# A change to a kernel

A Trainium2 kernel in Tile. Each change is traced through the code before it is run; then its result is given, and at the end why.

## The inputs

From the reference program:

~~~python
D_MODEL = 2048
BATCH = 1
SEQ = 256
DEPTH = 1
HEAD_DIM = 128
N_HEADS_A = 8
D_A = N_HEADS_A * HEAD_DIM
DILATION_PATTERNS = ((128, 1), (512, 4), (2048, 16))
N_BUCKETS = 32
MAX_DISTANCE = 2048
CHUNK = 128
N_GROUPS_B = 8
D_GROUP_B = 128
D_B = N_GROUPS_B * D_GROUP_B
D_FF = 4 * D_MODEL
D_IN = 3 * D_A + 2 * D_B + 2 * D_MODEL
SPLITS = tuple(np.cumsum([D_A, D_A, D_A, D_B, D_B, D_MODEL]).tolist())
ALPHA = (2 * DEPTH) ** 0.25
BETA = (8 * DEPTH) ** -0.25
LN_EPS = 1e-5
NEG_INF = -1e30
kernel_name = "hybrid_dilated_attn_gmlp_block"
_first_inputs = setup_inputs
_narrow_inputs = setup_inputs
~~~

The reference program's inputs, by name, type and shape:

~~~text
x: float32 [1, 256, 2048]
w_in: float32 [1, 2048, 9216]
rel_bias: float32 [32, 8]
ln_v_gain: float32 [1, 1024]
ln_v_bias: float32 [1, 1024]
w_spatial: float32 [1, 8, 128, 128]
b_spatial: float32 [1, 8, 128]
w_proj_a: float32 [1, 1024, 2048]
w_proj_b: float32 [1, 1024, 2048]
w_out: float32 [1, 2048, 2048]
ln1_gain: float32 [1, 2048]
ln1_bias: float32 [1, 2048]
w_ff1: float32 [1, 2048, 8192]
b_ff1: float32 [1, 8192]
w_ff2: float32 [1, 8192, 2048]
b_ff2: float32 [1, 2048]
ln2_gain: float32 [1, 2048]
ln2_bias: float32 [1, 2048]
~~~

## The kernel

This version passes the check below.

~~~python
import math
from contextlib import ExitStack
import numpy as np
import concourse.bass as bass
import concourse.tile as tile
from concourse import mybir
from concourse.masks import make_identity
from concourse._compat import with_exitstack
F32 = mybir.dt.float32
F32R = mybir.dt.float32r
I32 = mybir.dt.int32
AF = mybir.ActivationFunctionType
ALU = mybir.AluOpType
AX = mybir.AxisListType
P = 128
S = 256
NT = S // P
D = 2048
H = 8
DH = 128
DA = H * DH
G = 8
DB = G * 128
FF = 4 * D
CW = 512
KC = 4
KH = 2
NRAW = 3
RING = tuple(f"R{i}" for i in range(6))
LOOK = len(RING) - 1
NCT = CW // P
WARM = (256, 256, 256, 128)
EARLY = 3
NBUCKET = 32
MAXDIST = 2048
ALPHA = 2.0 ** 0.25
EPS = 1e-5
NEG = -1e30
SCALE = DH ** -0.5
PATTERNS = ((128, 1), (512, 4), (2048, 16))
MAGIC = 0x5F3759DF
def shape_constants():
    m = np.arange(384)
    n = 255 - m
    nf = np.maximum(n, 1).astype(np.float32)
    ex = NBUCKET // 2
    large = ex + (np.log(nf / np.float32(ex)) / np.float32(math.log(MAXDIST / ex))
                  * np.float32(NBUCKET - ex)).astype(np.int32)
    bucket = np.where(n < ex, np.maximum(n, 0), np.minimum(large, NBUCKET - 1))
    def count(k):
        return sum(((k >= 0) & (k % d == 0) & (k <= w)).astype(np.float32) for w, d in PATTERNS)
    oh = np.zeros((P, 384), np.float32)
    oh[bucket, 383 - m] = 1.0
    oh[NBUCKET, 383 - m] = np.where(count(n) > 0, 0.0, NEG)
    mult = count(128 + np.arange(P)[:, None] - np.arange(256)[None, :])
    return oh, mult.astype(np.float32)
@with_exitstack
def block_kernel(ctx: ExitStack, tc: tile.TileContext, xT, x, w_in, rel_bias, lnv_g, lnv_b, wsT, b_sp,
                 w_pa, w_pb, w_out, ln1_g, ln1_b, ln1_gT, ln1_bT, w_ff1, b_ff1, w_ff2, b_ff2, ln2_g, ln2_b,
                 c_oh, c_mult, out):
    nc = tc.nc
    big = ctx.enter_context(tc.tile_pool(name="big", bufs=1))
    raws = ctx.enter_context(tc.tile_pool(name="raws", bufs=NRAW))
    work = ctx.enter_context(tc.tile_pool(name="work", bufs=2))
    small = ctx.enter_context(tc.tile_pool(name="small", bufs=2))
    dram = ctx.enter_context(tc.tile_pool(name="dram", bufs=1, space=bass.MemoryType.DRAM))
    ps = ctx.enter_context(tc.tile_pool(name="ps", bufs=6, space=bass.MemoryType.PSUM))
    psx = ctx.enter_context(tc.tile_pool(name="psx", bufs=2, space=bass.MemoryType.PSUM))
    ctx.enter_context(tc.manual_schedule())
    def f32(ap):
        return ap.bitcast(F32)
    def bcast(src, n, off=0):
        return bass.AP(tensor=src.tensor, offset=src.offset + off, ap=[[0, P], [1, n]])
    def hilo(hi, lo, src):
        nc.scalar.activation(hi, src, AF.Copy)
        nc.vector.tensor_tensor(lo, src, f32(hi), op=ALU.subtract)
    chunks, pieces, steps = [], [], []
    raw_t, load_with, split_with, load_post = {}, {}, {}, {}
    free = []
    state = dict(split=0)
    class Group:
        def __init__(self, src, col, nk, act, mode, evac, row=0, tags=(), early=None, after=None):
            self.src, self.col, self.nk, self.act, self.mode, self.evac = src, col, nk, act, mode, evac
            self.row, self.tags, self.early, self.after = row, tags, early, after
            self.p = {}
    def add_pieces(g, sizes=None, cs=None):
        out = []
        for c in cs or range(g.nk // KC):
            r0 = g.row + c * KC * P
            chunks.append(g.src[r0:r0 + KC * P, g.col:g.col + CW].rearrange("(k p) n -> p k n", p=P))
            k0 = 0
            for n in (sizes or {}).get(c, (KH,) * (KC // KH)):
                out.append(len(pieces))
                pieces.append(dict(g=g, chunk=len(chunks) - 1, k0=k0, k=c * KC + k0, n=n, last=k0 + n == KC, uses=0))
                k0 += n
        return out
    def add_step(piece, part, first=False, last=False):
        pieces[piece]["uses"] += 1
        steps.append((piece, part, first, last))
        return len(steps) - 1
    def add_group(g, sizes=None):
        hs = add_pieces(g, sizes)
        for h in hs:
            add_step(h, "all", h == hs[0], h == hs[-1])
    def issue_load(j):
        if j >= len(chunks):
            return
        raw_t[j] = raws.tile([P, KC, CW], F32, name="raw")
        parts = [(h["k0"], h["n"]) for h in pieces if h["chunk"] == j] if j < 4 else [(0, KC)]
        for k0, n in parts:
            nc.sync.dma_start(raw_t[j][:, k0:k0 + n, :], chunks[j][:, k0:k0 + n, :])
            if j in load_with:
                load_with[j](k0, n)
    lows = []
    def emit_low(h):
        sl = raw_t[h["chunk"]][:, h["k0"]:h["k0"] + h["n"], :]
        nc.vector.tensor_tensor(h["lo"], sl, f32(h["hi"]), op=ALU.subtract)
        if h["last"]:
            issue_load(h["chunk"] + NRAW)
            for f in load_post.pop(h["chunk"], []):
                f()
    def emit_lows(n):
        for _ in range(n):
            emit_low(lows.pop(0))
    def emit_splits():
        while state["split"] < len(pieces):
            h = pieces[state["split"]]
            early = h["g"].early
            if lows and early is None:
                return
            tags = h["g"].tags
            tag = next((t for t in free if t in tags), None) or next((t for t in free if t in RING), None)
            if tag is None:
                return
            free.remove(tag)
            if h["chunk"] in split_with:
                split_with[h["chunk"]](h["k0"], h["n"])
            n = h["n"]
            t = big.tile([P, 2, KH, CW], F32R, name="w2", tag=tag)
            h["tag"], h["hi"], h["lo"] = tag, t[:, 0, :n, :], t[:, 1, :n, :]
            sl = raw_t[h["chunk"]][:, h["k0"]:h["k0"] + n, :]
            nc.scalar.activation(h["hi"], sl, AF.Copy)
            state["split"] += 1
            if early is not None and h["k"] >= early * KH:
                lows.append(h)
            else:
                emit_low(h)
    def bank(g, i):
        if i not in g.p:
            g.p[i] = ps.tile([P, CW], F32, name="mm")
        return g.p[i]
    def run_step(s):
        piece, part, first, last = steps[s]
        h = pieces[piece]
        g, n, k0 = h["g"], h["n"], h["k"]
        hi, lo = h["hi"], h["lo"]
        if g.mode == "as":
            toks = range(NT) if part == "all" else [part]
            if n == 1:
                ps_ = [bank(g, i) for i in toks]
                av = g.act(k0)
                a = [[av[:, e * S + i * P:e * S + (i + 1) * P] for e in range(2)] for i in toks]
                for i in toks:
                    nc.tensor.matmul(ps_[i], a[i][0], hi[:, 0], start=first, stop=False)
                    nc.tensor.matmul(ps_[i], a[i][1], hi[:, 0], start=False, stop=False)
                for i in toks:
                    nc.tensor.matmul(ps_[i], a[i][0], lo[:, 0], start=False, stop=False)
            for i in toks if n > 1 else ():
                t, cs = (i[0], slice(i[1] * S, (i[1] + 1) * S)) if isinstance(i, tuple) else (i, slice(0, CW))
                p = bank(g, i)[:, cs]
                for kk in range(n):
                    av = g.act(k0 + kk)
                    ah, al = av[:, t * P:(t + 1) * P], av[:, S + t * P:S + (t + 1) * P]
                    nc.tensor.matmul(p, ah, hi[:, kk, cs], start=first and kk == 0, stop=False)
                    nc.tensor.matmul(p, ah, lo[:, kk, cs], start=False, stop=False)
                    nc.tensor.matmul(p, al, hi[:, kk, cs], start=False, stop=last and kk == n - 1)
        else:
            toks = {"lo01": (0, 1), "lo23": (2, 3)}.get(part, range(NCT))
            for ot in toks:
                p = bank(g, ot)
                ws_ = slice(ot * P, (ot + 1) * P)
                for kk in range(n):
                    av = g.act(k0 + kk)
                    st, en = first and kk == 0, last and kk == n - 1
                    if part == "all":
                        nc.tensor.matmul(p, hi[:, kk, ws_], av, start=st, stop=False)
                    if part in ("all", "lo01", "lo23"):
                        nc.tensor.matmul(p[:, :S], lo[:, kk, ws_], av[:, :S], start=False, stop=en)
                    if part in (0, 1):
                        ts = slice(part * P, (part + 1) * P)
                        nc.tensor.matmul(p.rearrange("p (a t) -> p a t", a=2)[:, :, ts], hi[:, kk, ws_],
                                         av.rearrange("p (a t) -> p a t", a=2)[:, :, ts], start=st, stop=False)
        h["uses"] -= 1
        if h["uses"] == 0:
            free.append(h["tag"])
        if last:
            for i in toks:
                g.evac(i, g.p.pop(i))
            if g.after and not g.p:
                g.after()
    later, rounds = [], []
    def halves(p, bias=None):
        t = work.tile([P, S], F32, name="half", tag="half", bufs=3)
        if bias is None:
            nc.scalar.activation(t, p[:, S:], AF.Copy)
        else:
            nc.scalar.activation(t, p[:, S:], AF.Identity, bias=bias)
        s = work.tile([P, S], F32, name="sum", tag="sum", bufs=7)
        nc.vector.tensor_tensor(s, p[:, :S], t, op=ALU.add)
        return s
    def quads(name, tags):
        return [big.tile([P, 4, 2 * S], F32R, name=f"{name}{i}", tag=t) for i, t in enumerate(tags)]
    xs = quads("xs", [f"S1{i}" for i in range(4)])
    qT = big.tile([P, H, S], F32, name="qT", tag="A0")
    kT = big.tile([P, H, S], F32, name="kT", tag="A1")
    vN = big.tile([P, NT, DA], F32, name="vN", tag="A2")
    Bt = big.tile([P, H, S], F32, name="Bt", tag="A3")
    attnT = quads("attnT", ["A4", "A5"])
    vb = big.tile([P, NT, DB], F32, name="vb", tag="S5")
    lnv = big.tile([P, 2, DB], F32, name="lnv", tag="S6")
    wb = big.tile([P, 2, G, P], F32, name="wb", tag="W")
    ws, bsp = wb[:, 0], wb[:, 1]
    mult = big.tile([P, S], F32, name="mult")
    ident = big.tile([P, P], F32, name="ident")
    bff1 = big.tile([P, FF // P], F32, name="bff1")
    gb1 = big.tile([P, 2, D // P], F32, name="gb1")
    c15 = big.tile([P, 1], F32, name="c15")
    tiles = {}
    def bias_rows():
        rb = work.tile([P, P], F32, name="rb", tag="pt")
        oh = work.tile([P, 384], F32, name="oh", tag="e")
        nc.gpsimd.memset(rb, 0.0)
        nc.gpsimd.memset(rb[NBUCKET:NBUCKET + 1, :H], 1.0)
        nc.sync.dma_start(rb[:NBUCKET, :H], rel_bias)
        nc.sync.dma_start(oh, c_oh)
        tiles["rb"], tiles["oh"] = rb, oh
    def bias_toeplitz():
        pr = psx.tile([P, CW], F32, name="aux")
        nc.tensor.matmul(pr[:, :384], tiles["rb"], tiles["oh"], start=True, stop=True)
        rows = work.tile([H, 384], F32, name="rows", tag="s")
        nc.scalar.activation(rows, pr[:H, :384], AF.Copy)
        scr = dram.tile([H, 384], F32, name="scr")
        nc.gpsimd.dma_start(scr, rows)
        base = scr[:, :]
        nc.gpsimd.dma_start(Bt, bass.AP(tensor=base.tensor, offset=base.offset + 1,
                                        ap=[[1, P], [384, H], [1, S]]))
    att = {}
    def attn_scores(h):
        p = psx.tile([P, CW], F32, name="aux")
        nc.tensor.matmul(p[:, :P], qT[:, h, :P], kT[:, h, :P], start=True, stop=True)
        nc.tensor.matmul(p[:, P:P + S], qT[:, h, P:], kT[:, h, :], start=True, stop=True)
        s = work.tile([P, P + S], F32, name="s", tag="s")
        ng = small.tile([P, NT], F32, name="ng")
        den = small.tile([P, NT], F32, name="den")
        for t, (sl, bt) in enumerate(((slice(0, P), Bt[:, h, P - 1::-1]), (slice(P, P + S), Bt[:, h, ::-1]))):
            nc.vector.scalar_tensor_tensor(s[:, sl], p[:, sl], SCALE, bt, op0=ALU.mult, op1=ALU.add)
            nc.vector.tensor_reduce(ng[:, t:t + 1], s[:, sl], axis=AX.X, op=ALU.max, negate=True)
        e = work.tile([P, P + S], F32, name="e", tag="e")
        for t, (sl, mu) in enumerate(((slice(0, P), mult[:, P:]), (slice(P, P + S), mult))):
            nc.scalar.activation(e[:, sl], s[:, sl], AF.Exp, bias=ng[:, t:t + 1])
            nc.vector.scalar_tensor_tensor(s[:, sl], e[:, sl], 1.0, mu, op0=ALU.mult, op1=ALU.mult,
                                           accum_out=den[:, t:t + 1])
        rec = small.tile([P, NT], F32, name="rec")
        nc.vector.reciprocal(rec, den)
        for t, sl in enumerate((slice(0, P), slice(P, P + S))):
            nc.vector.tensor_scalar(e[:, sl], s[:, sl], rec[:, t:t + 1], None, op0=ALU.mult)
        att[h] = e
    def attn_transpose(h):
        e = att[h]
        p = psx.tile([P, CW], F32, name="aux")
        for c in range(3):
            nc.tensor.transpose(p[:, c * P:(c + 1) * P], e[:, c * P:(c + 1) * P], ident)
        pt = work.tile([P, P + S], F32, name="pt", tag="pt")
        nc.scalar.activation(pt, p[:, :P + S], AF.Copy)
        att[h] = pt
    def attn_values(h):
        pt = att.pop(h)
        p = psx.tile([P, CW], F32, name="aux")
        nc.tensor.matmul(p[:, :S], vN[:, 0, h * DH:(h + 1) * DH], pt[:, :S], start=True, stop=False)
        nc.tensor.matmul(p[:, P:S], vN[:, 1, h * DH:(h + 1) * DH], pt[:, S:], start=False, stop=True)
        d = attnT[h // 4][:, h % 4, :]
        hilo(d[:, :S], d[:, S:], p[:, :S])
    def rsqrt(var, n):
        v = small.tile([P, n], F32, name="rv")
        hv = small.tile([P, n], F32, name="rh")
        y = small.tile([P, n], F32, name="ry")
        t = small.tile([P, n], F32, name="rt")
        nc.vector.tensor_scalar(v, var, EPS, None, op0=ALU.add)
        nc.vector.tensor_scalar(hv, var, EPS, -0.5, op0=ALU.add, op1=ALU.mult)
        nc.vector.tensor_scalar(y.bitcast(I32), v.bitcast(I32), -0.5, float(MAGIC), op0=ALU.mult, op1=ALU.add)
        for _ in range(3):
            if n == 1:
                nc.vector.scalar_tensor_tensor(t, y, hv, y, op0=ALU.mult, op1=ALU.mult)
            else:
                nc.vector.tensor_tensor(t, y, y, op=ALU.mult)
                nc.vector.tensor_tensor(t, t, hv, op=ALU.mult)
            nc.vector.scalar_tensor_tensor(y, t, 1.5, y, op0=ALU.add, op1=ALU.mult)
        return y
    def rsqrt_act(var):
        v, hv, y, t = (small.tile([P, 1], F32, name=n) for n in ("rv", "rh", "ry", "rt"))
        nc.vector.tensor_scalar(v, var, EPS, None, op0=ALU.add)
        nc.vector.tensor_scalar(hv, var, EPS, -0.5, op0=ALU.add, op1=ALU.mult)
        nc.vector.tensor_scalar(y.bitcast(I32), v.bitcast(I32), -0.5, float(MAGIC), op0=ALU.mult, op1=ALU.add)
        for _ in range(3):
            nc.scalar.activation(t, y, AF.Copy, scale=hv)
            nc.scalar.activation(t, t, AF.Identity, scale=y, bias=c15)
            nc.scalar.activation(y, y, AF.Copy, scale=t)
        return y
    def ln_stats(t):
        mv = small.tile([P, 2], F32, name="mv", bufs=4)
        nc.vector.bn_aggr(mv, tiles["st"][:, t, :, :].rearrange("p a b -> p (a b)"))
        tiles["mv", t], tiles["r", t] = mv, rsqrt(mv[:, 1:2], 1)
    def ln_v_stats():
        st = tiles["vst"]
        mv = small.tile([P, NT, 2], F32, name="mvv")
        for t in range(NT):
            nc.vector.bn_aggr(mv[:, t, :], st[:, t, :, :].rearrange("p a b -> p (a b)"))
        tiles["vmv"], tiles["vr"] = mv, rsqrt(mv[:, :, 1], NT)
    def ln_v(t, c):
        mv, r = tiles["vmv"], tiles["vr"]
        sl = slice(c * CW, (c + 1) * CW)
        nc.vector.scalar_tensor_tensor(vb[:, t, sl], vb[:, t, sl], mv[:, t, 0:1], lnv[:, 0, sl],
                                       op0=ALU.subtract, op1=ALU.mult)
        nc.vector.scalar_tensor_tensor(vb[:, t, sl], vb[:, t, sl], r[:, t:t + 1], lnv[:, 1, sl],
                                       op0=ALU.mult, op1=ALU.add)
    def gmlp(g):
        uT = tiles["uT"]
        if g == 0:
            tiles["gmlpT"] = quads("gmlpT", ["S40", "S41"])
        p = psx.tile([P, CW], F32, name="aux")
        for c in range(NT):
            nc.tensor.matmul(p[:, c * P:(c + 1) * P], vb[:, c, g * P:(g + 1) * P], ws[:, g, :],
                             start=True, stop=True)
        z = work.tile([P, NT, P], F32, name="z", tag="half", bufs=3)
        nc.vector.tensor_tensor(z, p[:, :S].rearrange("p (c i) -> p c i", c=NT),
                                bsp[:, g:g + 1, :].to_broadcast([P, NT, P]), op=ALU.add)
        zz = work.tile([P, S], F32, name="zz", tag="sum", bufs=7)
        nc.vector.tensor_tensor(zz, z.rearrange("p c i -> p (c i)"), uT[:, g, :], op=ALU.mult)
        d = tiles["gmlpT"][g // 4][:, g % 4, :]
        rounds.append((hilo, d[:, :S], d[:, S:], zz))
    def ev_qk(dst, base):
        def ev(ot, p):
            t = work.tile([P, S], F32, name="half", tag="half", bufs=3)
            nc.scalar.activation(t, p[:, S:], AF.Copy)
            nc.vector.tensor_tensor(dst[:, base + ot, :], p[:, :S], t, op=ALU.add)
        return ev
    def ev_v(base):
        def ev(ot, p):
            nc.scalar.activation(vN[:, ot, base:base + CW], p, AF.Copy)
        return ev
    def ev_vb(c):
        def ev(ot, p):
            if c == 0 and ot == 0:
                tiles["vst"] = small.tile([P, NT, 2, 6], F32, name="vst", bufs=1)
            d = vb[:, ot, c * CW:(c + 1) * CW]
            nc.scalar.activation(d, p, AF.Gelu_apprx_tanh)
            nc.vector.bn_stats(tiles["vst"][:, ot, c, :], d)
        return ev
    def ev_u(base):
        def fin(ot, s):
            if base + ot == 0:
                tiles["uT"] = big.tile([P, G, S], F32, name="uT", tag="S6")
            nc.scalar.activation(tiles["uT"][:, base + ot, :], s, AF.Gelu_apprx_tanh)
        def ev(ot, p):
            later.append((fin, ot, halves(p)))
        return ev
    def ev_gate(w, g):
        def fin(ot, s):
            if w == 0 and ot == 0:
                tiles["G", g] = big.tile([P, 2, NCT, S], F32, name="gate", tag=f"A{g}")
            nc.scalar.activation(tiles["G", g][:, w, ot, :], s, AF.Sigmoid)
        def ev(ot, p):
            later.append((fin, ot, halves(p)))
        return ev
    def ev_ya(g):
        def fin(ot, s):
            gt = tiles["G", g]
            nc.vector.tensor_tensor(gt[:, 0, ot, :], gt[:, 0, ot, :], s, op=ALU.mult)
        def ev(ot, p):
            later.append((fin, ot, halves(p)))
        return ev
    def ev_yb(g):
        def fin(ot, s):
            if g == 0 and ot == 0:
                tiles["merged"] = quads("merged", [f"S1{i}" for i in range(4)])
            gt, d = tiles["G", g], tiles["merged"][g][:, ot, :]
            nc.vector.tensor_tensor(s, s, gt[:, 1, ot, :], op=ALU.mult)
            nc.vector.tensor_tensor(s, s, gt[:, 0, ot, :], op=ALU.add)
            rounds.append((hilo, d[:, :S], d[:, S:], s))
        def ev(ot, p):
            later.append((fin, ot, halves(p)))
        return ev
    def start_residual():
        for t in range(NT):
            tiles["y", t] = big.tile([P, D], F32, name="y", tag=f"S4{t}")
            nc.gpsimd.dma_start(tiles["y", t], x[t * P:(t + 1) * P, :])
        tiles["st"] = small.tile([P, NT, 4, 6], F32, name="st")
    def ev_out(c):
        def ev(t, p):
            y = tiles["y", t][:, c * CW:(c + 1) * CW]
            nc.vector.scalar_tensor_tensor(y, y, ALPHA, p, op0=ALU.mult, op1=ALU.add)
            nc.vector.bn_stats(tiles["st"][:, t, c, :], y)
            if c == 3:
                ln_stats(t)
                for k in range(4 if t == 0 else 1):
                    normalise(t, k)
        return ev
    def normalise(t, c):
        z = tiles["y", t][:, c * CW:(c + 1) * CW]
        if t == 0 or c == 0:
            nc.vector.tensor_scalar(z, z, tiles["mv", t][:, 0:1], tiles["r", t], op0=ALU.subtract, op1=ALU.mult)
            if t == 1:
                neg = tiles["neg", t] = small.tile([P, 1], F32, name="neg")
                nc.vector.scalar_tensor_tensor(neg, tiles["mv", t][:, 0:1], -1.0, tiles["r", t],
                                               op0=ALU.mult, op1=ALU.mult)
        else:
            nc.scalar.activation(z, z, AF.Identity, bias=tiles["neg", t], scale=tiles["r", t])
    def ln1_part(t, c):
        if t == 0 and c == 0:
            tiles["hT"] = quads("hT", ["S5", "A4", "A5", "W"])
        p = psx.tile([P, CW], F32, name="aux")
        for kk in range(4):
            k = c * 4 + kk
            nc.tensor.transpose(p[:, kk * P:(kk + 1) * P], tiles["y", t][:, k * P:(k + 1) * P], ident)
        if c < 3 and t == 1:
            normalise(t, c + 1)
        for e in range(2):
            hf = work.tile([P, 2, P], F32, name="hf", tag="se"[e])
            for kk in range(2):
                k = c * 4 + 2 * e + kk
                src, gn, bn = p[:, (2 * e + kk) * P:(2 * e + kk + 1) * P], gb1[:, 0, k:k + 1], gb1[:, 1, k:k + 1]
                if e:
                    nc.vector.tensor_scalar(hf[:, kk, :], src, gn, bn, op0=ALU.mult, op1=ALU.add)
                else:
                    nc.scalar.activation(hf[:, kk, :], src, AF.Identity, bias=bn, scale=gn)
            d = tiles["hT"][c][:, 2 * e:2 * e + 2, :]
            hi, lo = d[:, :, t * P:(t + 1) * P], d[:, :, S + t * P:S + (t + 1) * P]
            if e:
                nc.vector.tensor_copy(hi, hf)
            else:
                nc.scalar.activation(hi, hf, AF.Copy)
            nc.vector.tensor_tensor(lo, hf, f32(hi), op=ALU.subtract)
    def load_wide(key, src, tag):
        tiles[key] = big.tile([P, D], F32, name="wide", tag=tag)
        nc.sync.dma_start(tiles[key], bcast(src, D))
    def residual2(c, part):
        sl = slice(c * CW, (c + 1) * CW)
        bb = tiles["b_ff2"][:, sl]
        if part == 0:
            nc.vector.scalar_tensor_tensor(bb, tiles["ln1_b"][:, sl], ALPHA, bb, op0=ALU.mult, op1=ALU.add)
        else:
            y = tiles["y", part - 1][:, sl]
            nc.vector.scalar_tensor_tensor(y, y, ALPHA, tiles["ln1_g"][:, sl], op0=ALU.mult, op1=ALU.mult)
            nc.vector.tensor_tensor(y, y, bb, op=ALU.add)
    def ev_ff1(f):
        def fin(ot, s):
            if ot == 0:
                tiles["a", f] = big.tile([P, NCT, 2 * S], F32R, name="a", tag=f"A{f % 4}")
            a = tiles["a", f]
            q = work.tile([P, S], F32, name="sq", tag="sum", bufs=7)
            nc.vector.scalar_tensor_tensor(q, s, 0.0, s, op0=ALU.max, op1=ALU.mult)
            rounds.append((hilo, a[:, ot, :S], a[:, ot, S:], q))
        def ev(ot, p):
            k = f * NCT + ot
            later.append((fin, ot, halves(p, bff1[:, k:k + 1])))
        return ev
    NB = FF // 1024
    LATE = ("A4", "A5", "W", "S10", "S11", "S12")
    def ev_ff2(blk, c):
        def ev(i, p):
            t, half = i if isinstance(i, tuple) else (i, None)
            y = tiles["y", t][:, c * CW:(c + 1) * CW]
            if blk == NB - 1 and c == 0:
                tiles["st2", t] = small.tile([P, 8, 6], F32, name="st2")
            if half is None:
                nc.vector.tensor_tensor(y, y, p, op=ALU.add)
            else:
                ys = y[:, half * S:(half + 1) * S]
                nc.vector.tensor_tensor(ys, ys, p[:, half * S:(half + 1) * S], op=ALU.add)
            if blk == NB - 1:
                for e in range(2) if half is None else (half,):
                    nc.vector.bn_stats(tiles["st2", t][:, 2 * c + e, :], y[:, e * S:(e + 1) * S])
                if c == 3 and half in (None, 1):
                    (ln2_last if t == NT - 1 else ln2_stats)(t)
        return ev
    def ln2_stats(t):
        mv = small.tile([P, 2], F32, name="mv", bufs=4)
        nc.vector.bn_aggr(mv, tiles["st2", t].rearrange("p a b -> p (a b)"))
        tiles["mv2", t], tiles["r2", t] = mv, rsqrt(mv[:, 1:2], 1)
    def ln2_scale(t, c):
        sl = slice(c * CW, (c + 1) * CW)
        z = tiles["y", t][:, sl]
        nc.vector.scalar_tensor_tensor(z, z, tiles["mv2", t][:, 0:1], tiles["ln2_g"][:, sl],
                                       op0=ALU.subtract, op1=ALU.mult)
    def ln2_shift(t, c, parts=1):
        w = CW // parts
        for k in range(parts):
            sl = slice(c * CW + k * w, c * CW + (k + 1) * w)
            z = tiles["y", t][:, sl]
            nc.vector.scalar_tensor_tensor(z, z, tiles["r2", t], tiles["ln2_b"][:, sl], op0=ALU.mult, op1=ALU.add)
            nc.sync.dma_start(out[t * P:(t + 1) * P, sl], z)
    def ln2_block(t, c):
        ln2_scale(t, c)
        ln2_shift(t, c)
    def ln2_last(t):
        mv = small.tile([P, 2], F32, name="mv", bufs=4)
        nc.vector.bn_aggr(mv, tiles["st2", t].rearrange("p a b -> p (a b)"))
        tiles["mv2", t] = mv
        r = tiles["r2", t] = rsqrt_act(mv[:, 1:2])
        pb = {}
        for c in (3,):
            pb[c] = psx.tile([P, CW], F32, name="aux")
            nc.tensor.matmul(pb[c], ident, tiles["ln2_b"][:, c * CW:(c + 1) * CW], start=True, stop=False)
        warm = ps.tile([P, CW], F32, name="mm")
        for _ in range(3):
            nc.tensor.matmul(warm, ident, tiles["ln2_b"][:, :CW], start=True, stop=True)
        for c in (3, 2, 0, 1):
            ln2_scale(t, c)
        dg = work.tile([P, P], F32, name="dg", tag="half", bufs=3)
        nc.scalar.activation(dg, ident, AF.Copy, scale=r)
        for c in (3,):
            sl = slice(c * CW, (c + 1) * CW)
            z = tiles["y", t][:, sl]
            nc.tensor.matmul(pb[c], dg, z, start=False, stop=True)
            nc.scalar.activation(z, pb[c], AF.Copy)
            nc.scalar.dma_start(out[t * P:(t + 1) * P, sl], z)
        ln2_shift(t, 2)
        ln2_shift(t, 0)
        ln2_shift(t, 1, 2)
    def quad(key):
        return lambda k: tiles[key][k // 4][:, k % 4, :]
    tiles["xs"], tiles["attnT"] = xs, attnT
    actx = quad("xs")
    side = {}
    def at(s, f, *a):
        side.setdefault(s, []).append((f, a))
    o_q, o_k, o_v = 0, DA, 2 * DA
    o_u, o_vb, o_ga, o_gb = 3 * DA, 3 * DA + DB, 3 * DA + 2 * DB, 3 * DA + 2 * DB + D
    gs = [Group(w_in, o_v + i * CW, 16, actx, "as", ev_v(i * CW)) for i in range(2)]
    for c in range(4):
        for g in gs:
            hs = add_pieces(g, {0: (1,) * KC} if g is gs[0] else None, (c,))
            for h in hs:
                add_step(h, "all", c == 0 and h == hs[0], c == 3 and h == hs[-1])
    for i in range(2):
        add_group(Group(w_in, o_q + i * CW, 16, actx, "ws", ev_qk(qT, i * NCT)))
    for i in range(2):
        add_group(Group(w_in, o_k + i * CW, 16, actx, "ws", ev_qk(kT, i * NCT)))
    at(len(steps) - 10, bias_toeplitz)
    s_att = len(steps)
    for h in range(H):
        at(s_att + 1 + 2 * h, attn_scores, h)
        at(s_att + 4 + 2 * h, attn_transpose, h)
        at(s_att + 6 + 2 * h, attn_values, h)
    for i in range(2):
        add_group(Group(w_in, o_vb + i * CW, 16, actx, "as", ev_vb(i)))
    at(len(steps), ln_v_stats)
    for i in range(4):
        at(len(steps) + 1 + i, ln_v, i % 2, i // 2)
    for i in range(2):
        add_group(Group(w_in, o_u + i * CW, 16, actx, "ws", ev_u(i * NCT)))
    for g in range(G):
        at(len(steps) + 3 + 2 * g, gmlp, g)
    for i in range(4):
        add_group(Group(w_in, o_ga + i * CW, 16, actx, "ws", ev_gate(0, i)))
    for i in range(4):
        add_group(Group(w_in, o_gb + i * CW, 16, actx, "ws", ev_gate(1, i)))
    for i in range(4):
        add_group(Group(w_pa, i * CW, 8, quad("attnT"), "ws", ev_ya(i)))
        add_group(Group(w_pb, i * CW, 8, quad("gmlpT"), "ws", ev_yb(i), after=start_residual if i == 3 else None))
    for i in range(3):
        add_group(Group(w_out, i * CW, 16, quad("merged"), "as", ev_out(i)))
    spare = ("A0", "A1", "A2", "A3", "S6")
    wide = tuple(f"S1{i}" for i in range(4))
    at(len(steps), free.extend, spare)
    g = Group(w_out, 3 * CW, 16, quad("merged"), "as", ev_out(3), tags=spare)
    hs = add_pieces(g)
    for t in range(NT):
        for h in hs:
            s = add_step(h, t, h == hs[0], h == hs[-1])
        for c in range(4):
            at((s + 4 + c + (c == 3)) if t == 0 else s + 5 + 2 * c, ln1_part, t, c)
    at(s + 9, free.extend, wide)
    at(s + 6, emit_lows, 1)
    for i in range(8 - EARLY - 1):
        at(s + 12 + i, emit_lows, 1)
    g = Group(w_ff1, 0, 16, quad("hT"), "ws", ev_ff1(0), tags=spare, early=EARLY)
    hs = add_pieces(g)
    for part in (0, 1, "lo01", "lo23"):
        for h in hs:
            s = add_step(h, part, part == 0 and h == hs[0], part not in (0, 1) and h == hs[-1])
    def ff1(f):
        add_group(Group(w_ff1, f * CW, 16, quad("hT"), "ws", ev_ff1(f), tags=wide if f == 1 else ()))
    def ff2(blk, c):
        return Group(w_ff2, c * CW, 8, lambda k: tiles["a", 2 * blk + k // NCT][:, k % NCT, :], "as",
                     ev_ff2(blk, c), row=blk * 1024, tags=LATE if blk == NB - 1 else ())
    ff1(1)
    s = len(steps)
    for i in range(4):
        for j in range(3):
            at(s + 13 + 3 * i + j, residual2, i, j)
    for b in range(1, NB):
        j = len(chunks)
        ff1(2 * b)
        ff1(2 * b + 1)
        if b == 1:
            for i, a in enumerate((("ln1_b", ln1_b, "S11"), ("b_ff2", b_ff2, "S10"), ("ln1_g", ln1_g, "S12"))):
                load_post[j + 2 * i] = [lambda a=a: load_wide(*a)]
        elif b < 4:
            load_post[j] = [lambda a=(("ln2_b", ln2_b, "S6"), ("ln2_g", ln2_g, "S13"))[b - 2]: load_wide(*a)]
        if b == NB - 1:
            at(len(steps), free.extend, LATE[:3])
        for c in range(4):
            add_group(ff2(b - 1, c))
    add_group(ff2(NB - 1, 0))
    hss = [add_pieces(ff2(NB - 1, c)) for c in range(1, 4)]
    for part, hs in ((0, hss[0]), (0, hss[1]), (0, hss[2]), (1, hss[0]), (1, hss[1]), ((1, 0), hss[2]), ((1, 1), hss[2])):
        for h in hs:
            s = add_step(h, part, h == hs[0], h == hs[-1])
        if part == 0 and hs is hss[2]:
            for c in range(4):
                at(s + 1 + 2 * c, ln2_block, 0, c)
    xr = xT.rearrange("(k p) s -> p k s", p=P)
    xraw = [big.tile([P, 8, S], F32, name="xraw", tag=f"S4{i}") for i in range(2)]
    def load_x(c):
        def f(k0, n):
            k = (c % 2) * 4 + k0
            nc.sync.dma_start(xraw[c // 2][:, k:k + n, :], xr[:, c * 4 + k0:c * 4 + k0 + n, :])
        return f
    def split_x(c):
        def f(k0, n):
            if c == 0:
                ks = [(k0, n)]
            else:
                ks = [(0, KC)] if k0 == 0 else []
            for k, m in ks:
                src = xraw[c // 2][:, (c % 2) * 4 + k:(c % 2) * 4 + k + m, :]
                hi, lo = xs[c][:, k:k + m, :S], xs[c][:, k:k + m, S:]
                nc.vector.tensor_copy(hi, src)
                nc.vector.tensor_tensor(lo, src, f32(hi), op=ALU.subtract)
        return f
    load_with.update({2 * c: load_x(c) for c in range(4)})
    split_with.update({2 * c: split_x(c) for c in range(4)})
    free.extend(RING)
    for j in range(NRAW):
        issue_load(j)
    idle = vb.rearrange("p t n -> p (t n)")
    nc.gpsimd.memset(idle[:, :S], 0.0)
    warm = psx.tile([P, CW], F32, name="aux")
    for w in WARM:
        nc.tensor.matmul(warm[:, :w], idle[:, :P], idle[:, :w], start=True, stop=True)
    make_identity(nc, ident)
    nc.gpsimd.memset(c15, 1.5)
    wide_loads = [(lnv[:, i, :], bcast(s, DB)) for i, s in enumerate((lnv_g, lnv_b))]
    wide_loads += [(ws, wsT), (bsp.rearrange("p g i -> p (g i)"), bcast(b_sp, DB)), (bff1, b_ff1),
                   (gb1[:, 0, :], ln1_gT), (gb1[:, 1, :], ln1_bT), (mult, c_mult)]
    for i, (d, s) in enumerate(wide_loads):
        load_post[7 + i] = [lambda d=d, s=s: nc.sync.dma_start(d, s)]
    load_post[6] = [bias_rows]
    def mask_spatial():
        nc.gpsimd.affine_select(ws, ws, pattern=[[0, G], [1, P]], compare_op=ALU.is_ge, fill=0.0,
                                base=0, channel_multiplier=-1)
    at(s_att, mask_spatial)
    for s in range(len(steps)):
        for f, a in side.get(s, []):
            if f == free.extend:
                f(*a)
        emit_splits()
        for _ in range(len(rounds)):
            f, *a = rounds.pop(0)
            f(*a)
        for _ in range(1 + (len(later) > 4) if later else 0):
            f, *a = later.pop(0)
            f(*a)
        run_step(s)
        for f, a in side.get(s, []):
            if f != free.extend:
                f(*a)
_OUTS = [((S, D), 'float32')]
def kernel(**inputs):
    import concourse.bacc as _bacc
    from concourse.bass_utils import run_bass_kernel_spmd as _run
    a = {k: np.asarray(v) for k, v in inputs.items()}
    oh, mult = shape_constants()
    c = np.ascontiguousarray
    feeds = [
        ("xT", c(a["x"][0].T)), ("x", c(a["x"][0])), ("w_in", c(a["w_in"][0])), ("rel_bias", c(a["rel_bias"])),
        ("lnv_g", c(a["ln_v_gain"][0])), ("lnv_b", c(a["ln_v_bias"][0])),
        ("wsT", c(a["w_spatial"][0].transpose(2, 0, 1))), ("b_sp", c(a["b_spatial"][0].reshape(-1))),
        ("w_pa", c(a["w_proj_a"][0])), ("w_pb", c(a["w_proj_b"][0])), ("w_out", c(a["w_out"][0])),
        ("ln1_g", c(a["ln1_gain"][0])), ("ln1_b", c(a["ln1_bias"][0])),
        ("ln1_gT", c(a["ln1_gain"][0].reshape(D // P, P).T)), ("ln1_bT", c(a["ln1_bias"][0].reshape(D // P, P).T)),
        ("w_ff1", c(a["w_ff1"][0])), ("b_ff1", c(a["b_ff1"][0].reshape(FF // P, P).T)),
        ("w_ff2", c(a["w_ff2"][0])), ("b_ff2", c(a["b_ff2"][0])),
        ("ln2_g", c(a["ln2_gain"][0])), ("ln2_b", c(a["ln2_bias"][0])),
        ("c_oh", oh), ("c_mult", mult),
    ]
    nc = _bacc.Bacc("TRN2", target_bir_lowering=False, num_devices=1, dynamic_dma_scratch_size=8192)
    arrays, args = {}, []
    for name, v in feeds:
        arrays[f"in_{name}_dram"] = v
        args.append(nc.dram_tensor(f"in_{name}_dram", v.shape, mybir.dt.from_np(v.dtype), kind="ExternalInput").ap())
    args.append(nc.dram_tensor("out_0_dram", (S, D), F32, kind="ExternalOutput").ap())
    with tile.TileContext(nc) as tc:
        block_kernel(tc, *args)
    r = _run(nc, [arrays], core_ids=[0])
    return r.results[0]["out_0_dram"].reshape(1, S, D)
~~~

## The check

Each version is built for the chip and then run in the instruction-level simulator with its race detector on. The run must end, and the outputs must be finite and agree with the reference within bounds. A version can fail by a data race, a semaphore race, a deadlock, NaN or inf, wrong values, a read of memory that it has not written, or a refusal by the build. The simulator fills memory that was never written with NaN and refuses most reads of bytes that still belong to an earlier tile. Tile gives a tile its slot at its first write; tiles of one tag take their slots in the order in which the code first writes them, while other ready work may be reordered; a deadlock over slots is found when the kernel is built.

## Change 1, to the kernel above

~~~diff
--- before.py
+++ after.py
@@ -29,6 +29,8 @@
 RING = tuple(f"R{i}" for i in range(6))
 LOOK = len(RING) - 1
 NCT = CW // P
+ORDER = ("F F F P1 F P1 F F F P5 F P5 F F F P6 F P6 F P3 P3 F P7 F P7 F "
+         "E P2 E P2 E E P4 E P4 E E E").split()
 WARM = (256, 256, 256, 128)
 EARLY = 3
 NBUCKET = 32
@@ -94,6 +96,12 @@
                 pieces.append(dict(g=g, chunk=len(chunks) - 1, k0=k0, k=c * KC + k0, n=n, last=k0 + n == KC, uses=0))
                 k0 += n
         return out
+    def add_held(g, key, done=None):
+        out = []
+        for k0 in range(0, KC, KH):
+            out.append(len(pieces))
+            pieces.append(dict(g=g, chunk=None, held=key, done=done, k0=k0, k=k0, n=KH, last=k0 + KH == KC, uses=0))
+        return out
     def add_step(piece, part, first=False, last=False):
         pieces[piece]["uses"] += 1
         steps.append((piece, part, first, last))
@@ -112,10 +120,16 @@
             if j in load_with:
                 load_with[j](k0, n)
     lows = []
+    def source(h):
+        t = tiles[h["held"]] if h["chunk"] is None else raw_t[h["chunk"]]
+        return t[:, h["k0"]:h["k0"] + h["n"], :]
     def emit_low(h):
-        sl = raw_t[h["chunk"]][:, h["k0"]:h["k0"] + h["n"], :]
+        sl = source(h)
         nc.vector.tensor_tensor(h["lo"], sl, f32(h["hi"]), op=ALU.subtract)
-        if h["last"]:
+        if h["last"] and h["chunk"] is None:
+            if h["done"]:
+                h["done"]()
+        elif h["last"]:
             issue_load(h["chunk"] + NRAW)
             for f in load_post.pop(h["chunk"], []):
                 f()
@@ -138,8 +152,7 @@
             n = h["n"]
             t = big.tile([P, 2, KH, CW], F32R, name="w2", tag=tag)
             h["tag"], h["hi"], h["lo"] = tag, t[:, 0, :n, :], t[:, 1, :n, :]
-            sl = raw_t[h["chunk"]][:, h["k0"]:h["k0"] + n, :]
-            nc.scalar.activation(h["hi"], sl, AF.Copy)
+            nc.scalar.activation(h["hi"], source(h), AF.Copy)
             state["split"] += 1
             if early is not None and h["k"] >= early * KH:
                 lows.append(h)
@@ -154,6 +167,21 @@
         h = pieces[piece]
         g, n, k0 = h["g"], h["n"], h["k"]
         hi, lo = h["hi"], h["lo"]
+        if g.mode == "sum":
+            if first:
+                sums["p"] = psx.tile([P, CW], F32, name="aux")
+            p = sums["p"]
+            for kk in range(n):
+                ah, al = g.act(k0 + kk)
+                nc.tensor.matmul(p, ah, hi[:, kk], start=first and kk == 0, stop=False)
+                nc.tensor.matmul(p, ah, lo[:, kk], start=False, stop=False)
+                nc.tensor.matmul(p, al, hi[:, kk], start=False, stop=last and kk == n - 1)
+            h["uses"] -= 1
+            if h["uses"] == 0:
+                free.append(h["tag"])
+            if last:
+                g.evac(p)
+            return
         if g.mode == "as":
             toks = range(NT) if part == "all" else [part]
             if n == 1:
@@ -198,7 +226,7 @@
                 g.evac(i, g.p.pop(i))
             if g.after and not g.p:
                 g.after()
-    later, rounds = [], []
+    later, rounds, sums = [], [], {}
     def halves(p, bias=None):
         t = work.tile([P, S], F32, name="half", tag="half", bufs=3)
         if bias is None:
@@ -452,19 +480,130 @@
             y = tiles["y", part - 1][:, sl]
             nc.vector.scalar_tensor_tensor(y, y, ALPHA, tiles["ln1_g"][:, sl], op0=ALU.mult, op1=ALU.mult)
             nc.vector.tensor_tensor(y, y, bb, op=ALU.add)
+    def sum_of_acts(f, ot, q):
+        if f % 2 == 0:
+            return
+        if ot == 0:
+            for i in range(2):
+                tiles["ca", i] = big.tile([P, 2, NCT, 2, P], F32R, name="ca", tag=("S6", "S13")[i])
+        q0, t0, t1 = tiles["q", ot], slice(0, P), slice(P, S)
+        cb = work.tile([P, 4, P], F32, name="cb", tag="pt")
+        nc.vector.tensor_tensor(cb[:, 0], q0[:, t1], q[:, t1], op=ALU.subtract)
+        nc.vector.tensor_tensor(cb[:, 2], q0[:, t0], q0[:, t1], op=ALU.subtract)
+        nc.vector.tensor_tensor(cb[:, 1], cb[:, 0], q0[:, t0], op=ALU.subtract)
+        nc.vector.scalar_tensor_tensor(cb[:, 3], q[:, t0], -1.0, cb[:, 1], op0=ALU.mult, op1=ALU.subtract)
+        for i in range(2):
+            d = tiles["ca", i][:, :, ot]
+            rounds.append((hilo, d[:, :, 0], d[:, :, 1], cb[:, 2 * i:2 * i + 2]))
     def ev_ff1(f):
         def fin(ot, s):
             if ot == 0:
                 tiles["a", f] = big.tile([P, NCT, 2 * S], F32R, name="a", tag=f"A{f % 4}")
             a = tiles["a", f]
-            q = work.tile([P, S], F32, name="sq", tag="sum", bufs=7)
+            summed = f // 2 in SUMMED
+            if summed and f % 2 == 0:
+                q = tiles["q", ot] = work.tile([P, S], F32, name="q0", tag="es"[ot // 2])
+            else:
+                q = work.tile([P, S], F32, name="sq", tag="sum", bufs=7)
             nc.vector.scalar_tensor_tensor(q, s, 0.0, s, op0=ALU.max, op1=ALU.mult)
             rounds.append((hilo, a[:, ot, :S], a[:, ot, S:], q))
+            if summed:
+                sum_of_acts(f, ot, q)
         def ev(ot, p):
             k = f * NCT + ot
             later.append((fin, ot, halves(p, bff1[:, k:k + 1])))
         return ev
     NB = FF // 1024
+    SUMMED = range(1, NB - 1)
+    def held_load(blk, i):
+        def block(r, c):
+            r0 = blk * 1024 + r * CW
+            return w_ff2[r0:r0 + CW, c * CW:(c + 1) * CW].rearrange("(k p) n -> p k n", p=P)
+        tiles["b", i] = big.tile([P, KC, CW], F32, name="held", tag=("S10", "S11")[i])
+        nc.gpsimd.dma_start(tiles["b", i], block(0, i))
+        if i == 1:
+            nc.gpsimd.dma_start(tiles["b", 1], block(1, 1), accum_op=ALU.add)
+    def held_add(blk, r, c):
+        def f():
+            r0 = blk * 1024 + r * CW
+            nc.gpsimd.dma_start(tiles["b", 0], w_ff2[r0:r0 + CW, c * CW:(c + 1) * CW]
+                                .rearrange("(k p) n -> p k n", p=P), accum_op=ALU.add)
+        return f
+    def products(blk):
+        def plain(r, t):
+            def f(k):
+                v = tiles["a", 2 * blk + r][:, k, :]
+                return v[:, t * P:(t + 1) * P], v[:, S + t * P:S + (t + 1) * P]
+            return f
+        def summed(i):
+            def f(k):
+                v = tiles["ca", i // 2][:, i % 2, k]
+                return v[:, 0], v[:, 1]
+            return f
+        def ev(into):
+            def f(p):
+                if isinstance(into, tuple):
+                    d = tiles["y", into[0]][:, into[1] * CW:(into[1] + 1) * CW]
+                else:
+                    if ("acc", into) not in tiles:
+                        if "acc" not in tiles:
+                            tiles["acc"] = big.tile([P, 4, CW], F32, name="acc", tag="S12")
+                        d = tiles["acc", into] = tiles["acc"][:, into]
+                        nc.scalar.activation(d, p, AF.Copy)
+                        return
+                    d = tiles["acc", into]
+                nc.vector.tensor_tensor(d, d, p, op=ALU.add)
+            return f
+        more = blk + 1 in SUMMED
+        out = {}
+        for name, act, b, done, into in (
+                ("P1", plain(0, 0), 0, held_add(blk, 0, 1), 0),
+                ("P5", summed(0), 0, held_add(blk, 1, 1), 1),
+                ("P6", summed(1), 0, held_add(blk, 1, 0), 2),
+                ("P3", summed(3), (1, 1), None, (0, 1)),
+                ("P7", summed(2), 1, (lambda: held_load(blk + 1, 1)) if more else None, 3),
+                ("P2", plain(1, 0), (1, 0), None, (0, 0)),
+                ("P4", plain(1, 1), 0, (lambda: held_load(blk + 1, 0)) if more else None, (1, 0))):
+            if isinstance(b, int):
+                g = Group(None, 0, KC, act, "sum", ev(into))
+                out[name] = lambda g=g, b=b, done=done: add_held(g, ("b", b), done)
+            else:
+                g = Group(w_ff2, b[1] * CW, KC, act, "sum", ev(into), row=blk * 1024 + b[0] * CW)
+                out[name] = lambda g=g: add_pieces(g)
+        return out
+    def collect(i):
+        y = [[tiles["y", t][:, c * CW:(c + 1) * CW] for c in range(2)] for t in range(NT)]
+        p1, p5, p6, p7 = (tiles["acc"][:, k] for k in range(4))
+        d, a, b, op = ((y[0][0], y[0][0], p1, ALU.add), (y[0][1], y[0][1], p5, ALU.add), (p1, p1, p6, ALU.add),
+                       (y[0][1], y[0][1], p1, ALU.subtract), (p7, p7, p1, ALU.add), (y[1][0], y[1][0], p7, ALU.add),
+                       (y[1][1], y[1][1], p5, ALU.add), (y[1][1], y[1][1], p7, ALU.subtract))[i]
+        nc.vector.tensor_tensor(d, a, b, op=op)
+    def mixed(b):
+        made = {"F": [ff1_group(2 * b), ff1_group(2 * b + 1)], "E": [ff2(b - 1, c) for c in (2, 3)]}
+        prods = products(b - 1)
+        if b - 1 == SUMMED[0]:
+            for i in range(2):
+                at(len(steps) - 7, held_load, b - 1, i)
+        left = {}
+        queue = {"F": [], "E": []}
+        for name in ORDER:
+            if name in prods:
+                if name not in left:
+                    hs = prods[name]()
+                    left[name] = [(h, h == hs[0], h == hs[-1]) for h in hs]
+                q = left[name]
+            else:
+                q = queue[name]
+                if not q:
+                    g = made[name].pop(0)
+                    for c in range(g.nk // KC):
+                        q.append((g, c, None))
+                if q[0][2] is None:
+                    g, c, _ = q.pop(0)
+                    hs = add_pieces(g, None, (c,))
+                    q[:0] = [(h, c == 0 and h == hs[0], c == g.nk // KC - 1 and h == hs[-1]) for h in hs]
+            h, f, l = q.pop(0)
+            add_step(h, "all", f, l)
     LATE = ("A4", "A5", "W", "S10", "S11", "S12")
     def ev_ff2(blk, c):
         def ev(i, p):
@@ -589,6 +728,8 @@
     for part in (0, 1, "lo01", "lo23"):
         for h in hs:
             s = add_step(h, part, part == 0 and h == hs[0], part not in (0, 1) and h == hs[-1])
+    def ff1_group(f):
+        return Group(w_ff1, f * CW, 16, quad("hT"), "ws", ev_ff1(f))
     def ff1(f):
         add_group(Group(w_ff1, f * CW, 16, quad("hT"), "ws", ev_ff1(f), tags=wide if f == 1 else ()))
     def ff2(blk, c):
@@ -601,17 +742,21 @@
             at(s + 13 + 3 * i + j, residual2, i, j)
     for b in range(1, NB):
         j = len(chunks)
+        if b - 1 in SUMMED:
+            mixed(b)
+            continue
         ff1(2 * b)
         ff1(2 * b + 1)
         if b == 1:
             for i, a in enumerate((("ln1_b", ln1_b, "S11"), ("b_ff2", b_ff2, "S10"), ("ln1_g", ln1_g, "S12"))):
                 load_post[j + 2 * i] = [lambda a=a: load_wide(*a)]
-        elif b < 4:
-            load_post[j] = [lambda a=(("ln2_b", ln2_b, "S6"), ("ln2_g", ln2_g, "S13"))[b - 2]: load_wide(*a)]
-        if b == NB - 1:
-            at(len(steps), free.extend, LATE[:3])
         for c in range(4):
             add_group(ff2(b - 1, c))
+    at(len(steps), free.extend, LATE[:3])
+    for i, a in enumerate((("ln2_b", ln2_b, "S6"), ("ln2_g", ln2_g, "S13"))):
+        load_post[len(chunks) + i] = [lambda a=a: load_wide(*a)]
+    for i in range(8):
+        at(len(steps) + i // 2, collect, i)
     add_group(ff2(NB - 1, 0))
     hss = [add_pieces(ff2(NB - 1, c)) for c in range(1, 4)]
     for part, hs in ((0, hss[0]), (0, hss[1]), (0, hss[2]), (1, hss[0]), (1, hss[1]), ((1, 0), hss[2]), ((1, 1), hss[2])):
~~~

### Trace

1. Hunks in order. `ORDER` lists 40 step names. `add_held` makes pieces with `chunk=None` that read `tiles["b", i]`. `source` serves both kinds of piece, and `emit_low` calls `done` for held ones. `run_step` gains mode `"sum"` on one `psx` bank. `sums` is added. `sum_of_acts` writes `ca` in S6 and S13 through `cb` (tag "pt"). `ev_ff1` puts q0 under tags "e" and "s". `SUMMED` is 1..6. `held_load`/`held_add` use S10 and S11 with accumulating gpsimd DMAs. `products` puts `acc` in S12. `collect` folds `acc` into y. The FF loop calls `mixed(b)` for b=2..7, moves the ln2 wide loads after the loop, and puts `collect` at steps `len(steps)` to `len(steps)+3`.

2. Does ORDER count out? F occurs 16 times (two groups of 8 pieces), E occurs 8 times (two groups of 4), and seven products occur twice. 16+8+14 = 38, so the 40 of step 1 is corrected to 38 names. Every group is fully consumed.

3. Space. `cb` is 4*128*4 = 2048 bytes against 1536 for `pt`, two slots, so growth is 1024. In bytes: 21 tags of 8192 (R0-5, A0-5, S10-13, S5, S6, W, S40, S41) give 172032; constants about 1952; raws 24576; work before 3072+7168+9216 = 19456; small about 1570 with padding. That is near 219590 before and 220610 after. With `dynamic_dma_scratch_size=8192` the room is 229376-8192 less small reserves, about 221000. It fits by some 400 bytes. `ca` (2*4*2*128*4), `held` and `acc` are each 8192 bytes, exactly a slot.

4. Legality. Accumulating DMA is issued from gpsimd, where the DMA page of the Trainium skill allows it. Both dtypes are F32. The `"sum"` matmuls write [128, 512] F32, one bank, with `start` only on the first. VectorE `acc` updates take one PSUM input. These operands are legal.

5. Are the held bytes ordered? `held_add` is called after the low of a product's second piece, and the next product's split comes later in code. Tracked dependencies cover the DMA after those reads and before the next ones. The first `held_load` is at 7 steps before mixed(2), namely s+25, while `residual2` ends at s+13+9+2 = s+24. So S10 and S11 are no longer read as wide rows.

6. Is `ca` overwritten too soon? Block b's `ca` is first written by the hilo calls that a fin of the second F group queues. The last F stands after the second P7, and P5, P6, P3 and P7 are the only `ca` readers, all issued by then. q0 holds two slots of "e" and two of "s" for ot 0..3, and no other user of those tags remains in this phase. `cb` has two slots, and its hilo calls are queued in `rounds` and run on the next step. These close.

7. The algebra. With Atr for token block t and k half r: cb0 = A10-A11, cb1 = A10-A11-A00, cb2 = A00-A10. b0 goes B00, +B01, +B11, +B10; b1 is B01+B11. P1+P2 gives C00. P4+P7+P1+P6 = A10 B00 + A11 B10, right. P5-(P7+P1+P6) = A10 B01 + A11 B11, right.

8. C01 is P3+P5-P1-P6. P5-P1-P6 = A00 B01 + (A00-A10+A11) B11, so P3 must be (A01+A10-A11-A00) B11. The code has `q[:, t0], -1.0, cb[:, 1], op0=ALU.mult, op1=ALU.subtract`, which is -A01-cb1, the negative. `ev((0, 1))` adds P3, and `collect` item 1 and item 3 do not touch its sign. So tokens 0..127, columns 512..1023 would be wrong for six of eight blocks. This is a values fault, provided the run reaches the end.

9. S12 over the end of the loop. `acc` is allocated once in S12 and read last by `collect`, whose calls come after `run_step(L)` to `run_step(L+3)`, L being `len(steps)` after the loop. Who else asks for S12? `LATE` still has "S10", "S11", "S12", and `ff2(NB - 1, c)` has `tags=LATE`. Are these names in `free`? `at(s + 9, free.extend, wide)` put S10..S13 there, `ff1(1)` used them, and `free.append(h["tag"])` returned them. No printed line removes them when `held`, `acc` or `ca` take those tags.

10. Run `emit_splits` near L. The six ring tags put the last E piece's split about six steps before L. The loop then goes on to the pieces of `ff2(7, 0)`. `next((t for t in free if t in tags))` finds S10, S11 and S12 free, so pieces 0, 1 and 2 take exactly those three, whatever their order; A4, A5 and W arrive only at L. Even at the latest, piece 0 must be split before `run_step(L)`, and the loop does not stop there. So a `w2` tile in S12 is written in code before any `collect` call.

11. S10 and S11 there: the last reader of b0 is the low of P4 and that of b1 is the low of P7, both earlier splits. They release. S12 does not.

12. Follow S12. The new tile's first write is `nc.scalar.activation(h["hi"], ...)`, and it needs `acc` released, which depends on every accessor, `collect` included. On VectorE the same piece's `emit_low` stands before `collect` and reads that hi. ScalarE waits for `collect`; VectorE's subtract waits for ScalarE and stands in front of `collect`. The VectorE queue is strict FIFO by the TensorE page of the Trainium skill, so nothing passes it. `tc.manual_schedule()` is in force, so the code's order is taken as the queue order; its body is not printed. The cycle closes at build.

13. The ln2 wide loads: S6 and S13 are taken when chunk lows shortly before L are emitted, after the last P7 step, so `ca` has no later reader. S6 and S13 are not in `LATE`. This place closes.

14. Weighing. Two faults stand: the S12 slot cycle, on every pass through the tail and met when the kernel is built, and the reversed sign of P3, met only in the output. The forecast is a deadlock over S12, found first; should the scheduler lift `collect` above the splits, wrong values would be next.

Verdict before the run: it deadlocks (chance of passing: 3 in 100).

### Result

The version deadlocked.

~~~text
DeadlockException: Deadlock detected!
Tile w2_10597 (needed by I-10598, InstActivation from kernel.py::155) is waiting for a slot of tag 'S12' of pool 'big' (bufs=1); all of that tag's slots are held by acc_6498.
Tile raw_10610 (needed by I-10611, InstDMACopy from kernel.py::119) is waiting for a slot of tag 'raw' (without tag= or offset=, a tile's tag is its name) of pool 'raws' (bufs=3); all of that tag's slots are held by raw_10549, raw_10585, raw_10593.
If the tiles on a line above must be live at the same time, raise bufs= for their tag or give some of them another tag.
  line 849, in kernel: with tile.TileContext(nc) as tc:
~~~

## Trying a fix

Steps 9 to 12 found it: w2_10597, whose first write is I-10598 on ScalarE, waits for S12, held by acc_6498; raw_10610 queues behind it on three full raws. S12 must leave `free` until `collect` ends. Step 8's reversed P3 sign is mended too.

~~~diff
--- before.py
+++ after.py
@@ -492,5 +492,5 @@
         nc.vector.tensor_tensor(cb[:, 2], q0[:, t0], q0[:, t1], op=ALU.subtract)
         nc.vector.tensor_tensor(cb[:, 1], cb[:, 0], q0[:, t0], op=ALU.subtract)
-        nc.vector.scalar_tensor_tensor(cb[:, 3], q[:, t0], -1.0, cb[:, 1], op0=ALU.mult, op1=ALU.subtract)
+        nc.vector.tensor_tensor(cb[:, 3], q[:, t0], cb[:, 1], op=ALU.add)
         for i in range(2):
             d = tiles["ca", i][:, :, ot]
@@ -585,4 +585,5 @@
             for i in range(2):
                 at(len(steps) - 7, held_load, b - 1, i)
+            at(len(steps), free.remove, "S12")
         left = {}
         queue = {"F": [], "E": []}
@@ -758,4 +759,5 @@
     for i in range(8):
         at(len(steps) + i // 2, collect, i)
+    at(len(steps) + 4, free.extend, ("S12",))
     add_group(ff2(NB - 1, 0))
     hss = [add_pieces(ff2(NB - 1, c)) for c in range(1, 4)]
~~~

S12 now returns at L+4, after the last `collect` at L+3, so no `w2` write precedes an `acc` reader. The last twelve pieces of `ff2(7, 1..3)` are live together; six ring tags and six `LATE` tags, all free by L+4, hold them before L+15. `free.remove` finds S12 because `ff1(1)` ended long before. P3 becomes (A01+cb1) B11, as step 8 requires. A hidden race around the accumulating DMAs remains the main risk. Chance of passing: 87 in 100.

The patched version passed the check.

The pass confirms that the patched version builds without the wait over S12 and that its outputs agree with the reference; it was not run on a chip. The patch cures the fault. It gives up the last block's use of S12 before L+4. The S12 lines and the P3 line were tested only together, so neither is proven alone. S10 and S11 also stay in `free` while `held` uses them; there code order protects them, since their last reads precede the last block's splits.

## Why change 1 failed

The deciding rule comes from the check and the message: a bufs=1 slot passes on only when its holder is released, so every read of the holder has to stand where it can run before the next tile's first write.

Before the change S12 held `ln1_g`, last read by `residual2` long before any group with `tags=LATE` was split. The name could stay in `free` without harm, because nothing held the slot over the tail.

The values have a rule of their own: `scalar_tensor_tensor` with `op1=ALU.subtract` takes `in1` away from the scaled input. The factor -1.0 negates only `q[:, t0]`, and the subtraction negates `cb[:, 1]`, so both terms come out negative. The product is then added to y, and the sign has to be right in `cb`.

On a chip. The build stops while the instructions are being ordered, so no program exists and nothing reaches a chip.

The trace in hindsight. The forecast of a deadlock over S12 was right. Steps 9 to 12 decided it: they found S12 still in `free`, its early use by the last block, and `collect` behind it.

Step 1 is false where it says "`ORDER` lists 40 step names"; step 2 corrects it to 38.

The result settles that `acc` holds S12 while a `w2` activation waits. It does not show the VectorE link of step 12, which leans on `tc.manual_schedule()`, whose body is left out.

The second fault, of step 8, is real by the algebra: P3 needs A01+cb1 and the code forms -A01-cb1. Its effect was not run alone; the patched version has the sign mended.

To carry over. When a new long-lived tile takes a tag that a hand-kept free list also hands out, check every list that still offers the tag. Compare the first write under it with the tile's last read in code order.
